# Start-up loads of the first layer: a separate semaphore for the identity matrix, and input row blocks issued three ahead from inside the first normalisation loop

A Trainium2 kernel in raw Bass, reviewed for correctness before it was run.

## The reference

~~~python
import math
import jax, jax.numpy as jnp
from jax import lax
import numpy as np
D_MODEL = 1024
BATCH = 1
SEQ = 1024
DEPTH = 2
N_MIXERS = 3
EPS = 1e-6
NEG_BIG = -1e30
POOL_WINDOWS = (2, 4, 8, 16)
POOL_WIDTH = 2 * D_MODEL
POOL_GROUP = POOL_WIDTH // len(POOL_WINDOWS)
ATT_GROUPS = ((128, 1), (512, 4), (2048, 16))
ATT_HEAD_DIM = 128
ATT_HEADS = D_MODEL // ATT_HEAD_DIM
ATT_WIDTH = ATT_HEADS * ATT_HEAD_DIM
ROPE_DIM = ATT_HEAD_DIM // 4
ROPE_THETA = 500000.0
RET_HEADS = 4
RET_QK_DIM = D_MODEL // RET_HEADS
RET_V_DIM = 2 * D_MODEL // RET_HEADS
RET_QK = RET_HEADS * RET_QK_DIM
RET_V = RET_HEADS * RET_V_DIM
RET_CHUNK = 128
RET_THETA = 10000.0
RET_DECAY_BASE = 5.0
N_POOL_LAYERS = len(range(0, DEPTH, N_MIXERS))
N_ATT_LAYERS = len(range(1, DEPTH, N_MIXERS))
N_RET_LAYERS = len(range(2, DEPTH, N_MIXERS))
kernel_name = "hybrid_pool_dilattn_retention_encoder"
F32 = jnp.float32
def rms_norm(x, w):
    x32 = x.astype(F32)
    y = x32 * lax.rsqrt(jnp.mean(x32 * x32, axis=-1, keepdims=True) + EPS)
    return (y * w.astype(F32)).astype(x.dtype)
def rotary(x, pos, rot_dim, theta):
    half = rot_dim // 2
    inv_freq = 1.0 / (theta ** (jnp.arange(half, dtype=F32) * 2.0 / rot_dim))
    ang = pos.astype(F32)[:, None] * inv_freq[None, :]
    cos = jnp.cos(ang)[None, :, None, :]
    sin = jnp.sin(ang)[None, :, None, :]
    xr = x[..., :rot_dim].astype(F32)
    x1, x2 = xr[..., :half], xr[..., half:]
    rot = jnp.concatenate([x1 * cos - x2 * sin, x2 * cos + x1 * sin], axis=-1).astype(x.dtype)
    return jnp.concatenate([rot, x[..., rot_dim:]], axis=-1)
def centred_window_mean(u, window):
    B, S, C = u.shape
    cs = jnp.concatenate([jnp.zeros((B, 1, C), F32), jnp.cumsum(u.astype(F32), axis=1)], axis=1)
    t = jnp.arange(S)
    lo = jnp.clip(t - window // 2, 0, S)
    hi = jnp.clip(t - window // 2 + window, 0, S)
    count = (hi - lo).astype(F32)
    return (cs[:, hi] - cs[:, lo]) / count[None, :, None]
def pool_mixer(h, w_in, w_group, scale, w_out):
    B, S, _ = h.shape
    proj = h @ w_in
    u, gate = proj[..., :POOL_WIDTH], proj[..., POOL_WIDTH:]
    ug = u.reshape(B, S, len(POOL_WINDOWS), POOL_GROUP)
    pooled = jnp.stack([centred_window_mean(ug[:, :, g], w) for g, w in enumerate(POOL_WINDOWS)], axis=2)
    diff = (pooled - ug.astype(F32)).astype(h.dtype)
    mixed = jnp.einsum('bsgc,gcd->bsgd', diff, w_group).reshape(B, S, POOL_WIDTH) * scale
    return (mixed * jax.nn.silu(gate)) @ w_out
def dilated_window_attention(q, k, v, dilation, n_side):
    B, S, H, Dh = q.shape
    blk = n_side
    seg = dilation * blk
    Sp = -(-S // seg) * seg
    nblk = Sp // seg
    def to_sub(t):
        t = jnp.pad(t, ((0, 0), (0, Sp - S), (0, 0), (0, 0)))
        return t.reshape(B, nblk, blk, dilation, H, Dh).transpose(0, 3, 1, 2, 4, 5)
    def band(t):
        tp = jnp.pad(t, ((0, 0), (0, 0), (1, 1), (0, 0), (0, 0), (0, 0)))
        return jnp.concatenate([tp[:, :, :-2], tp[:, :, 1:-1], tp[:, :, 2:]], axis=3)
    qb = to_sub(q)
    kw, vw = band(to_sub(k)), band(to_sub(v))
    r = jnp.arange(dilation)[:, None, None]
    bidx = jnp.arange(nblk)[None, :, None]
    c = jnp.arange(3 * blk)
    key_sub = (bidx - 1) * blk + c[None, None, :]
    key_pos = key_sub * dilation + r
    key_ok = (key_sub >= 0) & (key_pos < S)
    offs = c[None, :] - blk - jnp.arange(blk)[:, None]
    band_ok = jnp.abs(offs) <= n_side
    mask = key_ok[:, :, None, :] & band_ok[None, None]
    scores = jnp.einsum('brnqhe,brnkhe->brnhqk', qb, kw).astype(F32) * (Dh ** -0.5)
    scores = jnp.where(mask[None, :, :, None], scores, NEG_BIG)
    m = jnp.max(scores, axis=-1, keepdims=True)
    p = jnp.exp(scores - m)
    den = jnp.sum(p, axis=-1, keepdims=True)
    o = jnp.einsum('brnhqk,brnkhe->brnhqe', p, vw.astype(F32)) / den
    lse = (m + jnp.log(den))[..., 0]
    o = o.transpose(0, 2, 4, 1, 3, 5).reshape(B, Sp, H, Dh)[:, :S]
    lse = lse.transpose(0, 2, 4, 1, 3).reshape(B, Sp, H)[:, :S]
    return o, lse
def dilated_attention_mixer(h, w_in, q_norm, k_norm, w_out):
    B, S, _ = h.shape
    n_g = len(ATT_GROUPS)
    proj = h @ w_in
    qkv = proj[..., :3 * n_g * ATT_WIDTH].reshape(B, S, n_g, 3, ATT_HEADS, ATT_HEAD_DIM)
    gate = proj[..., 3 * n_g * ATT_WIDTH:]
    pos = jnp.arange(S)
    outs, lses = [], []
    for g, (window, dil) in enumerate(ATT_GROUPS):
        q = rotary(rms_norm(qkv[:, :, g, 0], q_norm[g]), pos, ROPE_DIM, ROPE_THETA)
        k = rotary(rms_norm(qkv[:, :, g, 1], k_norm[g]), pos, ROPE_DIM, ROPE_THETA)
        o, lse = dilated_window_attention(q, k, qkv[:, :, g, 2], dil, window // (2 * dil))
        outs.append(o)
        lses.append(lse)
    weights = jax.nn.softmax(jnp.stack(lses, axis=0), axis=0)
    o = jnp.einsum('gbsh,gbshe->bshe', weights, jnp.stack(outs, axis=0))
    y = o.reshape(B, S, ATT_WIDTH).astype(h.dtype) * jax.nn.silu(gate)
    return y @ w_out
def retention_scan(q, k, v, log_gamma, include_diag):
    B, S, H, dk = q.shape
    dv = v.shape[-1]
    C = RET_CHUNK
    N = S // C
    def chunks(t):
        return t.astype(F32).reshape(B, N, C, H, t.shape[-1]).transpose(1, 0, 3, 2, 4)
    qc, kc, vc = chunks(q), chunks(k), chunks(v)
    i = jnp.arange(C, dtype=F32)
    diff = i[:, None] - i[None, :]
    keep = (diff >= 0) if include_diag else (diff > 0)
    inner_decay = jnp.where(keep[None], jnp.exp(jnp.where(keep, diff, 0.0)[None] * log_gamma[:, None, None]), 0.0)
    q_decay = jnp.exp((i + 1.0)[None, :] * log_gamma[:, None])[..., None]
    k_decay = jnp.exp((C - 1.0 - i)[None, :] * log_gamma[:, None])[..., None]
    chunk_decay = jnp.exp(C * log_gamma)[:, None, None]
    def step(state, inp):
        qi, ki, vi = inp
        inner = jnp.einsum('bhqd,bhkd->bhqk', qi, ki) * inner_decay
        out = jnp.einsum('bhqk,bhkv->bhqv', inner, vi) + jnp.einsum('bhqd,bhdv->bhqv', qi * q_decay, state)
        state = state * chunk_decay + jnp.einsum('bhkd,bhkv->bhdv', ki * k_decay, vi)
        return state, out
    _, out = lax.scan(step, jnp.zeros((B, H, dk, dv), F32), (qc, kc, vc))
    return out.transpose(1, 0, 3, 2, 4).reshape(B, S, H, dv)
def retention_mixer(h, w_in, decay_exp, w_out):
    B, S, _ = h.shape
    proj = h @ w_in
    qf, kf, qb, kb, v, gate = jnp.split(proj, [RET_QK, 2 * RET_QK, 3 * RET_QK, 4 * RET_QK, 4 * RET_QK + RET_V], axis=-1)
    pos = jnp.arange(S)
    scale = RET_QK_DIM ** -0.5
    def rot(t):
        return rotary(t.reshape(B, S, RET_HEADS, RET_QK_DIM), pos, RET_QK_DIM, RET_THETA)
    vh = v.reshape(B, S, RET_HEADS, RET_V_DIM)
    log_gamma = jnp.log1p(-jnp.exp2(-decay_exp.astype(F32)))
    fwd = retention_scan(rot(qf), rot(kf) * scale, vh, log_gamma[0], True)
    bwd = retention_scan(rot(qb)[:, ::-1], (rot(kb) * scale)[:, ::-1], vh[:, ::-1], log_gamma[1], False)[:, ::-1]
    y = fwd + bwd
    y = y * lax.rsqrt(jnp.mean(y * y, axis=-1, keepdims=True) + EPS)
    y = y.reshape(B, S, RET_V).astype(h.dtype) * jax.nn.silu(gate)
    return y @ w_out
def setup_inputs(seed: int = 0) -> dict:
    key = jax.random.key(seed)
    ks = jax.random.split(key, 20)
    n_g = len(ATT_GROUPS)
    def dense(k, shape, fan_in):
        return jax.random.normal(k, shape, F32) * (fan_in ** -0.5)
    def gain(k, shape):
        return 1.0 + 0.02 * jax.random.normal(k, shape, F32)
    x = jax.random.normal(ks[0], (BATCH, SEQ, D_MODEL), F32)
    pool_norm = gain(ks[1], (N_POOL_LAYERS, D_MODEL))
    pool_w_in = dense(ks[2], (N_POOL_LAYERS, D_MODEL, 2 * POOL_WIDTH), D_MODEL)
    pool_w_group = dense(ks[3], (N_POOL_LAYERS, len(POOL_WINDOWS), POOL_GROUP, POOL_GROUP), POOL_GROUP)
    pool_scale = gain(ks[4], (N_POOL_LAYERS, POOL_WIDTH))
    pool_w_out = dense(ks[5], (N_POOL_LAYERS, POOL_WIDTH, D_MODEL), POOL_WIDTH)
    att_norm = gain(ks[6], (N_ATT_LAYERS, D_MODEL))
    att_w_in = dense(ks[7], (N_ATT_LAYERS, D_MODEL, 3 * n_g * ATT_WIDTH + ATT_WIDTH), D_MODEL)
    att_q_norm = gain(ks[8], (N_ATT_LAYERS, n_g, ATT_HEAD_DIM))
    att_k_norm = gain(ks[9], (N_ATT_LAYERS, n_g, ATT_HEAD_DIM))
    att_w_out = dense(ks[10], (N_ATT_LAYERS, ATT_WIDTH, D_MODEL), ATT_WIDTH)
    ret_norm = gain(ks[11], (N_RET_LAYERS, D_MODEL))
    ret_w_in = dense(ks[12], (N_RET_LAYERS, D_MODEL, 4 * RET_QK + 2 * RET_V), D_MODEL)
    ret_decay = (RET_DECAY_BASE + jnp.arange(RET_HEADS, dtype=F32))[None, None, :] \
        + 0.1 * jax.random.normal(ks[13], (N_RET_LAYERS, 2, RET_HEADS), F32)
    ret_w_out = dense(ks[14], (N_RET_LAYERS, RET_V, D_MODEL), RET_V)
    return {"x": x,
            "pool_norm": pool_norm, "pool_w_in": pool_w_in, "pool_w_group": pool_w_group,
            "pool_scale": pool_scale, "pool_w_out": pool_w_out,
            "att_norm": att_norm, "att_w_in": att_w_in, "att_q_norm": att_q_norm,
            "att_k_norm": att_k_norm, "att_w_out": att_w_out,
            "ret_norm": ret_norm, "ret_w_in": ret_w_in, "ret_decay": ret_decay, "ret_w_out": ret_w_out}
def reference(x, pool_norm, pool_w_in, pool_w_group, pool_scale, pool_w_out,
              att_norm, att_w_in, att_q_norm, att_k_norm, att_w_out,
              ret_norm, ret_w_in, ret_decay, ret_w_out):
    for layer in range(DEPTH):
        kind, idx = layer % N_MIXERS, layer // N_MIXERS
        if kind == 0:
            h = rms_norm(x, pool_norm[idx])
            x = x + pool_mixer(h, pool_w_in[idx], pool_w_group[idx], pool_scale[idx], pool_w_out[idx])
        elif kind == 1:
            h = rms_norm(x, att_norm[idx])
            x = x + dilated_attention_mixer(h, att_w_in[idx], att_q_norm[idx], att_k_norm[idx], att_w_out[idx])
        else:
            h = rms_norm(x, ret_norm[idx])
            x = x + retention_mixer(h, ret_w_in[idx], ret_decay[idx], ret_w_out[idx])
    return x
_drawn_inputs = setup_inputs
def setup_inputs(seed=0):
    import zlib
    import numpy as np
    out = dict(_drawn_inputs(seed))
    spreads = {}
    factors = {'pool_norm': 3.948,
     'pool_scale': 6.204,
     'att_norm': 8.0,
     'att_q_norm': 8.0,
     'att_k_norm': 8.0}
    for name, (base, spread) in spreads.items():
        noise = np.random.default_rng([zlib.crc32(name.encode()), seed]).standard_normal(out[name].shape)
        drawn = base * np.exp(spread * noise) if base else spread * noise
        out[name] = __import__('jax').numpy.asarray(drawn.astype(out[name].dtype))
    for name, factor in factors.items():
        out[name] = (out[name] * factor).astype(out[name].dtype)
    return out
~~~

## The kernel before

This version passed the check below.

Parts that the change does not touch are left out, as marked.

~~~python
from contextlib import ExitStack
import concourse.bass as bass
from concourse import mybir
F32 = mybir.dt.float32
F32R = mybir.dt.float32r
I32 = mybir.dt.int32
ALU = mybir.AluOpType
ACT = mybir.ActivationFunctionType
AX_X = mybir.AxisListType.X
P = 128
EPS = 1e-6
ROPE = 32
SIDE = 64
STRIDE = (1, 4, 8)
WINDOWS = (2, 4, 8, 16)
PAD = 8
def encoder_program(nc, x, pool_norm, pool_w_in, pool_w_group, pool_scale, pool_w_out, att_norm, att_w_in,
                    att_q_norm, att_k_norm, att_w_out, ident_d, mask0_d, mask1_d, mask2_d, cos_d, sin_d,
                    edge_d, out):
    T, D = x.shape[1], x.shape[2]
    TB, KD = T // P, D // P
    PW = pool_w_out.shape[1]
    NG = len(WINDOWS)
    GB = PW // NG // P
    HD = P
    H = D // HD
    NA = len(STRIDE)
    HALF = 4
    SCALE = float(HD) ** -0.5
    TPAD = T + SIDE
    KW = T + 2 * SIDE
    NCHUNK = (H // HALF) * NA
    Q, K, V = range(3)
    PARTS = (K, V, Q)
    x2 = x[0]
    out2 = out[0]
    w_in0, w_out0 = pool_w_in[0], pool_w_out[0]
    w_in1, w_out1 = att_w_in[0], att_w_out[0]
    x1_d = nc.dram_tensor("x1_spill", (T, D), F32, kind="Internal").ap()
    u_d = nc.dram_tensor("u_spill", (NA, H, P, T), F32, kind="Internal").ap()
    st_d = nc.dram_tensor("stat_spill", (NA, 2, H, T), F32, kind="Internal").ap()
    o_d = nc.dram_tensor("merged_spill", (H, P, T), F32, kind="Internal").ap()
    f_d = nc.dram_tensor("factor_spill", (NA, H, T), F32, kind="Internal").ap()
# ... lines 44 to 83 left out
    NU = len(units)
# ... lines 85 to 88 left out
    with ctx:
        def sb(name, shape, dt, stack=ctx):
            return stack.enter_context(nc.sbuf_tensor(name, shape, dt))
        sems = {}
        def sem(name):
            if name not in sems:
                sems[name] = ctx.enter_context(nc.semaphore(name))
# ... lines 96 to 98 left out
        raw = sb("raw", [P, RAW, 1024], F32)
        ident = sb("ident", [P, P], F32)
        zero = sb("zero", [P, 1], F32)
        edge = sb("edge", [P, NG, 2, 8], F32)
# ... lines 103 to 107 left out
        with ExitStack() as l0:
            diff = sb("diff", [P, 2, GB, T], F32R, l0)
            diffh, diffl = diff[:, 0], diff[:, 1]
            w0 = sb("w0", [P, R0, 2, 1024], F32R, l0)
            zh = sb("zh", [P, 2, T], F32R, l0)
            zl = sb("zl", [P, 2, T], F32R, l0)
            xs = sb("xs", [P, TB, D], F32, l0)
            bufU = sb("bufU", [P, T + 2 * PAD], F32, l0)
            bufS = sb("bufS", [P, T + 2 * PAD], F32, l0)
            bufG = sb("bufG", [P, T], F32, l0)
        with ExitStack() as l1:
            w1 = sb("w1", [P, R1, 2, 1024], F32R, l1)
            uf = sb("uf", [P, 6, 512], F32, l1)
            with ExitStack() as la:
                qn = sb("qn", [P, 2, HALF * HD], F32, la)
                mask0 = sb("mask0", [P, 3, 256], F32, la)
                mask1 = sb("mask1", [P, 2, 256], F32, la)
                mask2 = sb("mask2", [P, P], F32, la)
                cosb = sb("cosb", [P, NA, TB, ROPE], F32, la)
                sinb = sb("sinb", [P, NA, TB, ROPE], F32, la)
                cosw = sb("cosw", [P, TB, ROPE], F32, la)
                sinw = sb("sinw", [P, TB, ROPE], F32, la)
                wrow = sb("wrow", [P, 2 * NA, ROPE], F32, la)
                wcol = sb("wcol", [P, 2 * NA], F32, la)
                ropeA = sb("ropeA", [P, HALF, ROPE], F32, la)
                ropeB = sb("ropeB", [P, HALF, ROPE], F32, la)
                qss = sb("qss", [P, HALF], F32, la)
                qvar = sb("qvar", [P, HALF], F32, la)
                qtmp = sb("qtmp", [P, HALF], F32, la)
                qrstd = sb("qrstd", [P, HALF], F32, la)
                qT = sb("qT", [P, 2, HALF, P], F32, la)
                kT = sb("kT", [P, HALF, KW], F32, la)
                vv = sb("vv", [P, TB, HALF * HD], F32, la)
                uo = sb("uo", [P, 2, HALF, P], F32, la)
                pp = sb("pp", [P, 2, 256], F32, la)
                pt = sb("pt", [P, 2, 256], F32, la)
                stat = sb("stat", [P, 2, HALF, TB], F32, la)
                statT = sb("statT", [2 * HALF * TB, P], F32, la)
            with ExitStack() as ly:
                yh = sb("yh", [P, H, T], F32R, ly)
                yl = sb("yl", [P, H, T], F32R, ly)
                yo = sb("yo", [P, 2, 512], F32, ly)
            with ExitStack() as ly:
                gate = sb("gate", [P, H, T], F32, ly)
                mixed = sb("mixed", [P, H, T], F32, ly)
            fm = uf[0:HALF * TB, NA, 0:NA * P].rearrange("p (g c) -> p g c", g=NA)
            fden = uf[0:HALF * TB, NA + 1, 0:NA * P].rearrange("p (g c) -> p g c", g=NA)
            ftot = uf[0:HALF * TB, NA + 2, 0:P]
            uf2 = gate[:, H - 3:H, :].rearrange("p a (b c) -> p (a b) c", b=2)
        pair = [ctx.enter_context(nc.psum_tensor(f"pair{i}", [P, 1024], F32)) for i in range(4)]
        def bank(i):
            return pair[i // 2][:, 512 * (i % 2):512 * (i % 2) + 512]
        def wview(u, lo):
            src, k, n = units[u]
            t = w0 if u < UNITS0 else w1
            return t[:, slot(u), 1 if lo else 0, :].rearrange("p (k c) -> p k c", k=k)
        xin = [sem(f"xin{i}") for i in range(TB)]
        raw_in = [sem(f"raw_in{i}") for i in range(RAW)]
        w_hi, w_lo, w_used = sem("w_hi"), sem("w_lo"), sem("w_used")
        const_in, zero_set = sem("const_in"), sem("zero_set")
        nw_in = sem("nw_in")
        sq_done, xn_done = sem("sq_done"), sem("xn_done")
        xt_done, hhi_done, hlo_done, hpad_done = sem("xt_done"), sem("hhi_done"), sem("hlo_done"), sem("hpad_done")
        u_done, g_done, m_done, o_done = sem("u_done"), sem("g_done"), sem("m_done"), sem("o_done")
        u_copied, d_ready, dhi_done, diff_done = sem("u_copied"), sem("d_ready"), sem("dhi_done"), sem("diff_done")
        silu_done, z_ready, zhi_done, z_done, o_added = (sem("silu_done"), sem("z_ready"), sem("zhi_done"),
                                                         sem("z_done"), sem("o_added"))
        x1_out = sem("x1_out")
        acon_in, kpad_set, wcol_set = sem("acon_in"), sem("kpad_set"), sem("wcol_set")
        proj_done, qsq_done = sem("proj_done"), sem("qsq_done")
        qn_done, rope_done, qt_done, qkT_done, v_done = (sem("qn_done"), sem("rope_done"), sem("qt_done"),
                                                         sem("qkT_done"), sem("v_done"))
        s_done, masked, p_done, ptr_done, pt_ready, pv_done, u_evac = (
            sem("s_done"), sem("masked"), sem("p_done"), sem("ptr_done"), sem("pt_ready"), sem("pv_done"),
            sem("u_evac"))
        u_out = [sem("u_out0"), sem("u_out1")]
        stT_done, st_evac, st_out = sem("stT_done"), sem("st_evac"), sem("st_out")
        f_in, f_sub, f_exp, f_ready, f_out = sem("f_in"), sem("f_sub"), sem("f_exp"), sem("f_ready"), sem("f_out")
        uf_in, merged, o_out = [sem("uf_in0"), sem("uf_in1")], sem("merged"), sem("o_out")
        o_in = [sem(f"o_in{i}") for i in range(HALF)]
        yg_done, ysilu_done, y_ready, yhi_done, y_done = (sem("yg_done"), sem("ysilu_done"), sem("y_ready"),
                                                          sem("yhi_done"), sem("y_done"))
        z1_done, out_ready = sem("z1_done"), sem("out_ready")
        x1_in = [sem(f"x1_in{i}") for i in range(3)]
        out_sent = [sem(f"out_sent{i}") for i in range(3)]
        dve_step, act_step, pool_step = sem("dve_step"), sem("act_step"), sem("pool_step")
        jobs = []
        for g in range(NG):
            jobs.append(("U", g, 0))
            if g:
                jobs += [("O", g - 1, 1, tb) for tb in range(TB)]
            jobs += [("U", g, c) for c in range(1, GB)]
            jobs += [("G", g, 0), ("M", g, 0), ("G", g, 1), ("M", g, 1), ("G", g, 2)]
            jobs += [("O", g, 0, tb) for tb in range(TB)]
            jobs += [("M", g, 2), ("G", g, 3), ("M", g, 3)]
        jobs += [("O", NG - 1, 1, tb) for tb in range(TB)]
        pair_of = {j: n % 4 for n, j in enumerate(jobs)}
        for n, j in enumerate(jobs[-TB:]):
            pair_of[j] = n % 3
        users = [None] * 4
        before = {}
        for j in jobs:
            before[j] = users[pair_of[j]]
            users[pair_of[j]] = j
        before["x"] = users[3]
        def released(job):
            kind, g = job[0], job[1]
            if kind == "U":
                return d_ready, GB * g + job[2] + 1
            if kind == "G":
                return silu_done, GB * g + job[2] + 1
            if kind == "M":
                return z_ready, GB * g + job[2] + 1
            return o_added, 2 * TB * g + TB * job[2] + job[3] + 1
        key_of = {n: key for key, n in unit_of.items()}
        def unit_released(u):
            key = key_of[u]
# ... lines 225 to 259 left out
        FIRST = (0, 1, 3, 4, 5, 6, 7)
        LEAD = 5
# ... lines 262 to 270 left out
        NT = NCHUNK * 3 * TB
# ... lines 272 to 383 left out
                    load_factors(H + 1)
                    load_merge(H + 2)
                    load_merge(H + 3)
                elif key == ("Y", 6):
                    load_merge(H + 4)
                    load_merge(H + 5)
                elif key == ("Y", 7):
                    load_merge(H + 6)
                    load_merge(H + 7)
        @block.gpsimd
        def _(pool):
            nc.gpsimd.memset(zero[:, :], 0.0).then_inc(zero_set, 1)
            pool.wait_ge(zero_set, 1)
            for u in range(NU):
                pool.wait_ge(raw_in[u % RAW], 16 * (u // RAW + 1))
                if u < UNITS0:
                    if u >= R0:
                        pool.wait_ge(*unit_released(u - R0))
                elif u < UNITS0 + R1:
                    if u < UNITS0 + 4:
                        pool.wait_ge(m_done, GB * NG)
                    else:
                        pool.wait_ge(*unit_released(UNITS0 - 1))
                else:
                    pool.wait_ge(*unit_released(u - R1))
                w = w0 if u < UNITS0 else w1
                hi, lo = w[:, slot(u), 0, :], w[:, slot(u), 1, :]
                r = raw[:, u % RAW, :]
                nc.gpsimd.tensor_tensor(hi, r, zero[:, 0:1].to_broadcast([P, 1024]), ALU.add).then_inc(w_hi, 1)
                pool.wait_ge(w_hi, u + 1)
                nc.gpsimd.tensor_tensor(lo, r, hi.bitcast(F32), ALU.subtract).then_inc(w_lo, 1)
        @block.tensor
        def _(pe):
            def three(out, lh, ll, rh, rl, first, last):
                nc.tensor.matmul(out, lh, rh, start=first, stop=False)
                nc.tensor.matmul(out, lh, rl, start=False, stop=False)
                return nc.tensor.matmul(out, ll, rh, start=False, stop=last)
            def transpose_x(layer, tb):
                n = layer * TB + tb
                pe.wait_ge(xn_done, n + 1)
                if tb:
                    pe.wait_ge(hlo_done, n)
                elif layer:
                    pe.wait_ge(*released(before["x"]))
                buf = (bufU, bufS)[tb % 2]
                for kd in range(KD):
                    last = nc.tensor.transpose(pair[3][:, kd * P:kd * P + P], buf[:, kd * P:kd * P + P], ident[:, :])
                last.then_inc(xt_done, 1)
            def features_by_tokens(u, pr, kdn, rh, rl, col=0):
                wh, wl = wview(u, False), wview(u, True)
                for kd in range(kdn):
                    for hf in range(2):
                        last = three(pair[pr][:, 512 * hf:512 * hf + 512], wh[:, kd, col:col + P],
                                     wl[:, kd, col:col + P], rh(kd, hf), rl(kd, hf), kd == 0, kd == kdn - 1)
                return last
            def tok(t):
                return lambda kd, hf: t[:, kd, 512 * hf:512 * hf + 512]
            pe.wait_ge(const_in, 16 * 3)
            transpose_x(0, 0)
            transpose_x(0, 1)
            for q in range(4):
                quarter = slice(256 * q, 256 * q + 256)
                for c in range(3):
                    if c == 0:
                        pe.wait_ge(hlo_done, 2 * q + 2)
                    if q == 0:
                        pe.wait_ge(w_lo, c + 1)
                    wh, wl = wview(unit_of[("U", 0, c)], False), wview(unit_of[("U", 0, c)], True)
                    for kd in range(KD):
                        last = three(pair[c][:, quarter], wh[:, kd, :], wl[:, kd, :], hTh[:, kd, quarter],
                                     hTl[:, kd, quarter], kd == 0, kd == KD - 1)
                    if q == 3:
                        last.then_inc(u_done, 1)
                    elif c < 2:
                        transpose_x(0, 2 * q + 2 + c)
            X_AFTER = (3, 4, 6, 7)
            for n, job in enumerate(jobs):
                if n < 3:
                    continue
                if before[job]:
                    pe.wait_ge(*released(before[job]))
                kind, g = job[0], job[1]
                pr = pair_of[job]
                if kind in "UG":
                    u = unit_of[job]
                    pe.wait_ge(w_lo, u + 1)
                    last = features_by_tokens(u, pr, KD, tok(hTh), tok(hTl))
                    last.then_inc(u_done if kind == "U" else g_done, 1)
                elif kind == "M":
                    c = job[2]
                    u = unit_of[("M", g, c // 2)]
                    pe.wait_ge(w_lo, u + 1)
                    pe.wait_ge(diff_done, GB * (g + 1))
                    last = features_by_tokens(u, pr, GB, tok(diffh), tok(diffl), P * (c % 2))
                    last.then_inc(m_done, 1)
                else:
                    po, tb = job[2], job[3]
                    us = [unit_of[("O", g, po, i)] for i in range(2)]
                    if tb == 0:
                        pe.wait_ge(w_lo, us[1] + 1)
                        pe.wait_ge(z_done, GB * g + 2 * po + 2)
                    for i in range(2):
                        for hf in range(2):
                            last = three(pair[pr][:, 512 * hf:512 * hf + 512], zh[:, i, P * tb:P * tb + P],
                                         zl[:, i, P * tb:P * tb + P], wview(us[i], False)[:, 0, 512 * hf:512 * hf + 512],
                                         wview(us[i], True)[:, 0, 512 * hf:512 * hf + 512], i == 0, i == 1)
                    last.then_inc(o_done, 1)
                    if (g, po) == (NG - 1, 1) and tb in X_AFTER:
                        transpose_x(1, X_AFTER.index(tb))
            def project(t, i):
                c, part, b = tile_at(t)
                u = unit_of[("A", c, part, i)]
                if i == 0 and t == TB:
                    pe.wait_ge(hpad_done, 2)
                if i == 0 and bank_before(t) >= 0:
# ... lines 499 to 513 left out
            def transpose_qk(t):
# ... lines 515 to 519 left out
                for h in range(HALF):
                    last = nc.tensor.transpose(bank(2)[:, P * h:P * h + P], qn[:, n % 2, P * h:P * h + P], ident[:, :])
                last.then_inc(qt_done, 1)
            def scores(n):
# ... lines 524 to 530 left out
            def transpose_p(n):
# ... lines 532 to 535 left out
                for i in range(key_cols(c % NA, b)[1] // P):
                    last = nc.tensor.transpose(bank(3 + n % 2)[:, P * i:P * i + P], pp[:, n % 2, P * i:P * i + P],
                                               ident[:, :])
                last.then_inc(ptr_done, 1)
            def values(n):
# ... lines 541 to 557 left out
            for t in range(TB // 2, NT + 3):
# ... lines 559 to 571 left out
                if attended(t) is None and attended(t - 1) is not None:
                    pe.wait_ge(qkT_done, qk_number(*tile_at(min(t - 2, NT - 1))) + 1)
                    nc.tensor.transpose(bank(2)[0:2 * HALF * TB, 0:P],
                                        stat[:, :, :, :].rearrange("p s h b -> p (s h b)"),
                                        ident[:, :]).then_inc(stT_done, 1)
                    pe.wait_ge(st_evac, attended(t - 1) // TB + 1)
                if 1 <= t <= NT and tile_at(t - 1)[1] == Q:
# ... lines 579 to 602 left out
                            hh = 2 * i + k
                            if n == 0:
                                pe.wait_ge(y_done, 2 * hh + 1)
                            last = three(bank(n % 2), yh[:, hh, P * tb:P * tb + P], yl[:, hh, P * tb:P * tb + P],
                                         wview(u, False)[:, k, :], wview(u, True)[:, k, :], hh == 0, hh == H - 1)
                        if tb == TB - 1 and i < 3:
                            last.then_inc(w_used, 1)
                    last.then_inc(z1_done, 1)
        @block.vector
        def _(dve):
            steps = [0]
            def link(ins):
                steps[0] += 1
                ins.then_inc(dve_step, 1)
                dve.wait_ge(dve_step, steps[0])
            def root_guess(v, y):
                link(nc.vector.tensor_scalar(y.bitcast(I32), v.bitcast(I32), -0.5, float(0x5F3759DF),
                                             ALU.mult, ALU.add))
            def newton(v, t, y, steps):
                for _ in range(steps):
                    link(nc.vector.scalar_tensor_tensor(out=t, in0=y, scalar=-0.5, in1=y, op0=ALU.mult, op1=ALU.mult))
                    link(nc.vector.tensor_tensor(t, t, v, ALU.mult))
                    link(nc.vector.scalar_tensor_tensor(out=y, in0=t, scalar=1.5, in1=y, op0=ALU.add, op1=ALU.mult))
            def add_out(g, po, tbs=range(TB)):
                for tb in tbs:
                    n = 2 * TB * g + TB * po + tb
                    dve.wait_ge(o_done, n + 1)
                    nc.vector.tensor_tensor(xs[:, tb, :], pair[pair_of[("O", g, po, tb)]][:, :], xs[:, tb, :],
                                            ALU.add).then_inc(o_added, 1)
            def norm_x(layer):
                def lows(tb):
                    n = layer * TB + tb
                    dve.wait_ge(hhi_done, n + 1)
                    nc.vector.tensor_tensor(hTl[:, :, P * tb:P * tb + P],
                                            pair[3][:, :].rearrange("p (k c) -> p k c", k=KD),
                                            hTh[:, :, P * tb:P * tb + P].bitcast(F32), ALU.subtract).then_inc(hlo_done, 1)
                for tb in range(TB):
                    n = layer * TB + tb
                    if layer:
                        add_out(NG - 1, 1, ((0,), (1,), (2, 3), (4, 5), (6, 7), (), (), ())[tb])
                    if tb == 0:
                        dve.wait_ge(nw_in, 16 * (layer + 1))
                    dve.wait_ge(sq_done, n + 1)
                    c = slice(tb, tb + 1)
                    link(nc.vector.tensor_scalar(var[:, c], ss[:, c], 1.0 / D, EPS, ALU.mult, ALU.add))
                    root_guess(var[:, c], rstd[:, c])
                    newton(var[:, c], tmp[:, c], rstd[:, c], 3)
                    buf = (bufU, bufS)[tb % 2]
                    nc.vector.scalar_tensor_tensor(out=buf[:, 0:D], in0=xs[:, tb, :], scalar=rstd[:, c],
                                                   in1=bufG[:, :], op0=ALU.mult, op1=ALU.mult).then_inc(xn_done, 1)
                    if tb >= 1:
                        lows(tb - 1)
                lows(TB - 1)
                if layer == 1:
                    dve.wait_ge(hlo_done, TB + 1)
                    nc.vector.tensor_copy(hTl[:, :, T:TPAD], hTl[:, :, 0:SIDE].bitcast(F32)).then_inc(hpad_done, 1)
            norm_x(0)
            dve.wait_ge(const_in, 16 * 3)
            def pool_block(g, c):
                n = GB * g + c
                w = WINDOWS[g]
                dve.wait_ge(u_copied, n + 1)
                src, dst, k = bufU, bufS, 1
                while k < w:
                    ext = w // 2 - k
                    lo, num = PAD - ext, T + 2 * ext
                    s = max(k // 2, 1)
                    a, b = (-1, 0) if k == 1 else (-s, s)
                    link(nc.vector.tensor_tensor(dst[:, lo:lo + num], src[:, lo + a:lo + a + num],
                                                 src[:, lo + b:lo + b + num], ALU.add))
                    src, dst, k = dst, src, 2 * k
                ends = src[:, PAD:PAD + T].rearrange("p (a b) -> p a b", b=8)[:, 0:TB * 16:TB * 16 - 1, :]
                link(nc.vector.tensor_tensor(ends, ends, edge[:, g, :, :], ALU.mult))
                mid = src[:, PAD:PAD + T]
                nc.vector.scalar_tensor_tensor(out=mid, in0=mid, scalar=1.0 / w, in1=pair[pair_of[("U", g, c)]][:, :],
                                               op0=ALU.mult, op1=ALU.subtract).then_inc(d_ready, 1)
                dve.wait_ge(dhi_done, n + 1)
                nc.vector.tensor_tensor(diffl[:, c, :], mid, diffh[:, c, :].bitcast(F32),
                                        ALU.subtract).then_inc(diff_done, 1)
                if w >= 8:
                    link(nc.vector.memset(bufU[:, 0:PAD], 0.0))
                    link(nc.vector.memset(bufU[:, PAD + T:], 0.0))
            def z_block(g, c):
                n = GB * g + c
                dve.wait_ge(silu_done, n + 1)
                dve.wait_ge(m_done, n + 1)
                nc.vector.scalar_tensor_tensor(out=bufG[:, :], in0=pair[pair_of[("M", g, c)]][:, :],
                                               scalar=pscale[:, n:n + 1], in1=bufG[:, :], op0=ALU.mult,
                                               op1=ALU.mult).then_inc(z_ready, 1)
                dve.wait_ge(zhi_done, n + 1)
                nc.vector.tensor_tensor(zl[:, c % 2, :], bufG[:, :], zh[:, c % 2, :].bitcast(F32),
                                        ALU.subtract).then_inc(z_done, 1)
            dve.wait_ge(xt_done, TB)
            link(nc.vector.memset(bufU[:, 0:PAD], 0.0))
            link(nc.vector.memset(bufU[:, PAD + T:], 0.0))
            for g in range(NG):
                pool_block(g, 0)
                if g:
                    add_out(g - 1, 1)
                for c in range(1, GB):
                    pool_block(g, c)
                z_block(g, 0)
                z_block(g, 1)
                add_out(g, 0)
                z_block(g, 2)
                z_block(g, 3)
            norm_x(1)
            dve.wait_ge(x1_out, 16 * TB)
            dve.wait_ge(acon_in, 16 * 9)
            dve.wait_ge(xn_done, 2 * TB)
            nc.vector.memset(kT[:, :, 0:SIDE], 0.0).then_inc(kpad_set, 1)
            nc.vector.memset(kT[:, :, SIDE + T:], 0.0).then_inc(kpad_set, 1)
            nc.vector.memset(wcol[0:ROPE, :], 1.0).then_inc(wcol_set, 1)
            def fold(g, part):
                i = NA * (part == K) + g
# ... lines 718 to 801 left out
                link(op)
                h, hf = m // 2, m % 2
                out = uf[:, 0, :] if m < H else mixed[:, h, 512 * hf:512 * hf + 512]
                link(nc.vector.tensor_tensor(buf[:, NA, :], buf[:, NA, :], buf[:, NA + 1, :], ALU.add))
                nc.vector.tensor_tensor(out, buf[:, NA, :], buf[:, NA + 2, :], ALU.add).then_inc(merged, 1)
            for t in range(NT + 3):
                c, part, b = tile_at(t - 1) if 1 <= t <= NT else (0, V, 1)
                stages = []
                if part != V:
                    if b == 0:
                        fold(c % NA, part)
                    stages = [mean_square, inverse_root, norm_and_rotate]
                for i, (s, tp, pv) in enumerate(slots(t)):
                    if s is not None:
                        row_max(s)
                    if tp is not None:
                        take_pt(tp)
                    if i < len(stages):
                        stages[i](t - 1)
                if t == factor_step:
                    factors(0)
                if t in merge_at:
                    merge(merge_at[t])
            factors(1)
            dve.wait_ge(pv_done, NCHUNK * TB * HALF)
            dve.wait_ge(st_out, 16 * 2 * NCHUNK)
            for i in range(2):
                dve.wait_ge(u_out[i], 16 * NCHUNK * TB // 2)
            for h in range(H):
                if h < HALF:
                    merge(H + 2 * h)
                    merge(H + 2 * h + 1)
                    dve.wait_ge(o_in[h], 16)
                else:
                    dve.wait_ge(merged, 2 * h + 2)
                dve.wait_ge(ysilu_done, h + 1)
                if h:
                    dve.wait_ge(y_done, 2 * h)
                for hf in range(2):
                    half_ = slice(512 * hf, 512 * hf + 512)
                    nc.vector.tensor_tensor(yo[:, hf, :], mixed[:, h, half_], gate[:, h, half_],
                                            ALU.mult).then_inc(y_ready, 1)
                for hf in range(2):
                    half_ = slice(512 * hf, 512 * hf + 512)
                    dve.wait_ge(yhi_done, 2 * h + hf + 1)
                    nc.vector.tensor_tensor(yl[:, h, half_], yo[:, hf, :], yh[:, h, half_].bitcast(F32),
                                            ALU.subtract).then_inc(y_done, 1)
            for n in range(2 * TB):
                dve.wait_ge(x1_in[n % 3], 16 * (n // 3 + 1))
                dve.wait_ge(z1_done, n + 1)
                s = n % 3
                nc.vector.tensor_tensor(uf[:, s, :], bank(n % 2), uf[:, s, :], ALU.add).then_inc(out_ready, 1)
        @block.scalar
        def _(act):
            steps = [0]
            act.dma_start(xs[:, 0, :], x2[0:P, :]).then_inc(xin[0], 16)
            act.dma_start(bufG[:, :], pool_norm[0:1, :].to_broadcast([P, D])).then_inc(nw_in, 16)
            act.dma_start(ident[:, :], ident_d).then_inc(const_in, 16)
            for tb in range(1, TB):
                act.dma_start(xs[:, tb, :], x2[P * tb:P * tb + P, :]).then_inc(xin[tb], 16)
            act.dma_start(pscale[:, :], pool_scale[0].rearrange("(c p) -> p c", p=P),
                          allow_slow_non_contiguous=True).then_inc(const_in, 16)
            act.dma_start(edge[:, :, :, :].rearrange("p g a b -> p (g a b)"),
                          edge_d.to_broadcast([P, NG * 16])).then_inc(const_in, 16)
            def load_tables():
                act.dma_start(cosb[:, :, :, :], cos_d.rearrange("g (b p) e -> p g b e", p=P)).then_inc(acon_in, 16)
                act.dma_start(sinb[:, :, :, :], sin_d.rearrange("g (b p) e -> p g b e", p=P)).then_inc(acon_in, 16)
                wr = wrow[:, :, :].rearrange("p (k g) e -> p k g e", k=2)
                wc = wcol[ROPE:P, :].rearrange("p (k g) -> p k g", k=2)
                for k, w in enumerate((att_q_norm, att_k_norm)):
                    act.dma_start(wr[:, k], w[0:1, :, 0:ROPE].to_broadcast([P, NA, ROPE])).then_inc(acon_in, 16)
                    act.dma_start(wc[:, k], w[0, :, ROPE:HD].rearrange("g e -> e g"),
                                  allow_slow_non_contiguous=True).then_inc(acon_in, 16)
                act.dma_start(mask0[:, :, :], mask0_d.rearrange("m p c -> p m c")).then_inc(acon_in, 16)
                act.dma_start(mask1[:, :, :], mask1_d.rearrange("m p c -> p m c")).then_inc(acon_in, 16)
                act.dma_start(mask2[:, :], mask2_d).then_inc(acon_in, 16)
            def norm_x(layer):
                def highs(tb):
                    n = layer * TB + tb
                    act.wait_ge(xt_done, n + 1)
                    nc.scalar.activation(hTh[:, :, P * tb:P * tb + P],
                                         pair[3][:, :].rearrange("p (k c) -> p k c", k=KD),
                                         ACT.Copy).then_inc(hhi_done, 1)
                for tb in range(TB):
                    n = layer * TB + tb
                    if layer == 0:
                        act.wait_ge(xin[tb], 16)
                    else:
                        act.wait_ge(o_added, 2 * TB * NG - TB + tb + 1)
                        act.dma_start(x1_d[P * tb:P * tb + P, :], xs[:, tb, :]).then_inc(x1_out, 16)
                        if tb == 5:
                            act.wait_ge(o_added, 2 * TB * NG)
                            load_tables()
                    if tb >= 2:
                        act.wait_ge(xt_done, n - 1)
                    buf = (bufU, bufS)[tb % 2]
                    nc.scalar.activation(buf[:, 0:D], xs[:, tb, :], ACT.Square,
                                         accum_out=ss[:, tb:tb + 1]).then_inc(sq_done, 1)
                    if tb >= 1:
                        highs(tb - 1)
                highs(TB - 1)
                if layer == 1:
                    act.wait_ge(hhi_done, TB + 1)
                    nc.scalar.activation(hTh[:, :, T:TPAD], hTh[:, :, 0:SIDE].bitcast(F32),
                                         ACT.Copy).then_inc(hpad_done, 1)
            norm_x(0)
            for g in range(NG):
                for c in range(GB):
                    n = GB * g + c
                    act.wait_ge(u_done, n + 1)
                    if n == 0:
                        act.wait_ge(xt_done, TB)
                    else:
                        act.wait_ge(diff_done, n)
                    nc.scalar.activation(bufU[:, PAD:PAD + T], pair[pair_of[("U", g, c)]][:, :],
                                         ACT.Copy).then_inc(u_copied, 1)
                    act.wait_ge(d_ready, n + 1)
                    if g:
                        act.wait_ge(m_done, GB * g)
                    fin = bufU if g % 2 else bufS
                    nc.scalar.activation(diffh[:, c, :], fin[:, PAD:PAD + T], ACT.Copy).then_inc(dhi_done, 1)
                for c in range(GB):
                    n = GB * g + c
                    act.wait_ge(g_done, n + 1)
                    if n == 0:
                        act.wait_ge(xn_done, TB)
                    else:
                        act.wait_ge(z_done, n)
                    nc.scalar.activation(bufG[:, :], pair[pair_of[("G", g, c)]][:, :], ACT.Silu).then_inc(silu_done, 1)
                    act.wait_ge(z_ready, n + 1)
                    if n >= 2:
                        act.wait_ge(o_done, 2 * TB * ((n - 2) // GB) + TB * ((n - 2) % GB // 2) + TB)
                    nc.scalar.activation(zh[:, c % 2, :], bufG[:, :], ACT.Copy).then_inc(zhi_done, 1)
            act.wait_ge(z_done, GB * NG)
            act.dma_start(bufG[:, :], att_norm[0:1, :].to_broadcast([P, D])).then_inc(nw_in, 16)
            norm_x(1)
            act.wait_ge(x1_out, 16 * TB)
            act.wait_ge(acon_in, 16 * 9)
            act.wait_ge(wcol_set, 1)
            act.wait_ge(kpad_set, 2)
            def square(t):
                n = qk_number(*tile_at(t))
                act.wait_ge(proj_done, t + 1)
                if n >= 2:
                    act.wait_ge(qt_done, n - 1)
# ... lines 947 to 1050 left out
_INS = ["x", "pool_norm", "pool_w_in", "pool_w_group", "pool_scale", "pool_w_out", "att_norm", "att_w_in",
        "att_q_norm", "att_k_norm", "att_w_out"]
def shape_constants(T):
    import numpy as np
    neg = np.float32(-1e30)
    ident = np.eye(P, dtype=np.float32)
    q, c = np.arange(P)[:, None], np.arange(256)[None, :]
    band = (c - q >= 0) & (c - q <= 2 * SIDE)
# ... lines 1059 to 1073 left out
    cos, sin = (np.stack([a[o] for o in order]) for a in (cos, sin))
    return {"ident": ident, "mask0": masks[0], "mask1": masks[1], "mask2": masks[2],
            "cos": np.concatenate([cos, cos], 2), "sin": np.concatenate([-sin, sin], 2),
            "edge": edge.reshape(1, -1)}
def kernel(**inputs):
# ... lines 1079 to 1085 left out
    for name, a in given.items():
        arrays[f"in_{name}_dram"] = a
        args.append(nc.dram_tensor(f"in_{name}_dram", a.shape, mybir.dt.from_np(a.dtype), kind="ExternalInput").ap())
    shape = inputs["x"].shape
    args.append(nc.dram_tensor("out_dram", shape, F32, kind="ExternalOutput").ap())
# ... lines 1091 to 1094 left out
~~~

## The change

The tensor engine needs only the identity matrix to begin transposing, so that load gets its own semaphore and the start no longer waits for the pool scale and edge tables. The vector engine waits for those two tables where it first uses them. The scalar engine queues only the first three row blocks of the input up front and issues each later block three trips ahead inside the first normalisation loop, so that the small constant loads and the first weights do not sit behind the whole input.

~~~diff
--- before.py
+++ after.py
@@ -163,9 +163,9 @@
             return t[:, slot(u), 1 if lo else 0, :].rearrange("p (k c) -> p k c", k=k)
         xin = [sem(f"xin{i}") for i in range(TB)]
         raw_in = [sem(f"raw_in{i}") for i in range(RAW)]
         w_hi, w_lo, w_used = sem("w_hi"), sem("w_lo"), sem("w_used")
-        const_in, zero_set = sem("const_in"), sem("zero_set")
+        const_in, ident_in, zero_set = sem("const_in"), sem("ident_in"), sem("zero_set")
         nw_in = sem("nw_in")
         sq_done, xn_done = sem("sq_done"), sem("xn_done")
         xt_done, hhi_done, hlo_done, hpad_done = sem("xt_done"), sem("hhi_done"), sem("hlo_done"), sem("hpad_done")
         u_done, g_done, m_done, o_done = sem("u_done"), sem("g_done"), sem("m_done"), sem("o_done")
@@ -437,9 +437,9 @@
                                      wl[:, kd, col:col + P], rh(kd, hf), rl(kd, hf), kd == 0, kd == kdn - 1)
                 return last
             def tok(t):
                 return lambda kd, hf: t[:, kd, 512 * hf:512 * hf + 512]
-            pe.wait_ge(const_in, 16 * 3)
+            pe.wait_ge(ident_in, 16)
             transpose_x(0, 0)
             transpose_x(0, 1)
             for q in range(4):
                 quarter = slice(256 * q, 256 * q + 256)
@@ -656,9 +656,9 @@
                 if layer == 1:
                     dve.wait_ge(hlo_done, TB + 1)
                     nc.vector.tensor_copy(hTl[:, :, T:TPAD], hTl[:, :, 0:SIDE].bitcast(F32)).then_inc(hpad_done, 1)
             norm_x(0)
-            dve.wait_ge(const_in, 16 * 3)
+            dve.wait_ge(const_in, 16 * 2)
             def pool_block(g, c):
                 n = GB * g + c
                 w = WINDOWS[g]
                 dve.wait_ge(u_copied, n + 1)
@@ -855,10 +855,10 @@
         def _(act):
             steps = [0]
             act.dma_start(xs[:, 0, :], x2[0:P, :]).then_inc(xin[0], 16)
             act.dma_start(bufG[:, :], pool_norm[0:1, :].to_broadcast([P, D])).then_inc(nw_in, 16)
-            act.dma_start(ident[:, :], ident_d).then_inc(const_in, 16)
-            for tb in range(1, TB):
+            act.dma_start(ident[:, :], ident_d).then_inc(ident_in, 16)
+            for tb in range(1, 3):
                 act.dma_start(xs[:, tb, :], x2[P * tb:P * tb + P, :]).then_inc(xin[tb], 16)
             act.dma_start(pscale[:, :], pool_scale[0].rearrange("(c p) -> p c", p=P),
                           allow_slow_non_contiguous=True).then_inc(const_in, 16)
             act.dma_start(edge[:, :, :, :].rearrange("p g a b -> p (g a b)"),
@@ -885,8 +885,10 @@
                 for tb in range(TB):
                     n = layer * TB + tb
                     if layer == 0:
                         act.wait_ge(xin[tb], 16)
+                        if tb + 3 < TB:
+                            act.dma_start(xs[:, tb + 3, :], x2[P * (tb + 3):P * (tb + 4), :]).then_inc(xin[tb + 3], 16)
                     else:
                         act.wait_ge(o_added, 2 * TB * NG - TB + tb + 1)
                         act.dma_start(x1_d[P * tb:P * tb + P, :], xs[:, tb, :]).then_inc(x1_out, 16)
                         if tb == 5:
~~~

## The check

The check is the build for the chip, then a run in the instruction-level simulator with its race detector on. The run must end, and the outputs must be finite and agree with the reference within bounds. The ways it can end:

A. it passes
B. a data race: two accesses to the same memory (SBUF, PSUM or DRAM) that nothing orders, a PSUM bank conflict among them
C. a semaphore race: a wait that different increments can meet, or an increment or clear that is not ordered with a wait and can change what the wait sees
D. deadlock or hang: instructions wait on each other for ever, whether the build finds the cycle, the simulator stops, or the run times out
E. NaN or inf turns up in an output or on the way
F. wrong values: finite, but they differ from the reference by more than the check allows
G. a read of memory that was never written or still holds another tile's data, or an access out of bounds
H. the build refuses the kernel: no space, an operand or instruction that the hardware rules do not allow, or a check of the builder such as low-precision accumulation
I. the chip stops the program with an error

## The review, before the run

**Constant counts.** `const_in` used to collect three loads: ident, pscale and edge. Ident now goes to `ident_in`, so two loads of 16 remain on `const_in`, for a total of 32.
- The vector engine waits `const_in, 16 * 2`, which is the full total. No partial sum from one load plus pieces of the other can meet it.
- The tensor engine waits `ident_in, 16`, and a single load feeds that semaphore, so the value 16 means the whole matrix has landed.
- No visible wait still asks for `16 * 3`. One left behind would never be met.

**Who relied on the old PE wait.** `ident` appears only as an operand of `nc.tensor.transpose`, and the tensor engine issues all of those after its own wait. `pscale` is read in `z_block` and `edge` in `pool_block`. Both run on the vector engine after `dve.wait_ge(const_in, 16 * 2)`. No visible scalar or Pool instruction reads either table, so no ordering passed through the tensor engine is lost.

**Coverage of xs.** `for tb in range(1, 3)` together with the first load issues blocks 0, 1 and 2. Inside the loop, `if tb + 3 < TB` with TB = 8 holds for tb = 0 to 4 and issues blocks 3 to 7. Each block is loaded exactly once, and the source slice `P * (tb + 3):P * (tb + 4)` is 128 rows and matches its slot. The branch is under `layer == 0`, so layer 1 does not reload over the residual.

**Ordering on xs.** Every block has its own slice and its own `xin[tb]`, so loads in flight do not share a semaphore.
- The scalar engine's Square of block tb follows `act.wait_ge(xin[tb], 16)`.
- The vector engine reads `xs[:, tb, :]` after `sq_done` n+1, which that Square increments.
- `add_out` writes xs much later on the same vector queue.
- No slot is reused during the load, so no write-after-read hazard arises.

**Deadlock through the late issue.** This is the real new dependence. Block 7 is issued in trip 4, after `highs(2)` in trip 3 has waited for `xt_done` 3.
- Transpose 2 sits on the tensor engine behind `hlo_done` 2 and `w_lo` 1, inside q = 0, c = 0.
- `hlo_done` 2 needs blocks 0 and 1, plus `highs(1)`, which runs in trip 2 and needs block 2. All three are queued up front.
- `w_lo` 1 to 3 need `raw_in` and the Pool split. Those units are the first in the ring, and the Pool code for them waits on nothing from xs.
- Later quarters follow the same pattern. q = 1 needs `hlo_done` 4, hence `highs(3)` in trip 4, hence block 4, issued in trip 1. q = 3 needs `hlo_done` 8, hence block 7, issued in trip 4, whose own needs end at transpose 2. The chain always runs backwards, so there is no cycle.

**Other points.**
- `bufG` still receives `pool_norm` under `nw_in`, unchanged.
- The `bufU`/`bufS` alternation still uses `act.wait_ge(xt_done, n - 1)`.
- `pair[3]` reuse is untouched: `transpose_x` still waits for `hlo_done` n.
- One more semaphore brings the visible list to around a hundred, below the 256 the Trainium skill's overview gives.
- Shapes, dtypes, SBUF space and arithmetic are unchanged, so numerics match the passing version.

**Least trusted place.** The sync engine's block is mostly left out. If it held the first weight loads back on a late `xin`, such as block 7, the new issue order would close a cycle. A hidden wait on `const_in` at 48 would also hang. The visible Pool and tensor code gives no sign of either, and the omitted regions are stated to be untouched by the change.

Chances: A 94%, B 2%, C 1%, D 2%, E 0.2%, F 0.3%, G 0.3%, H 0.1%, I 0.1%.

Forecast: A

## The result

The version passed the check.

## Which parts matter

Each of these was run through the same check:

- the change without its part at lines 441 to 441 (from `pe.wait_ge(const_in, 16 * 3)`) of the kernel before: deadlocked ("DeadlockException: Deadlock detected! / simulate(): machine quiescent with 20 timeline(s) still parked — deadlock: /   core 0 I-11360: parked on SemWait { wait: SyncWait { sync_type: semaphore, id: 120, ant_name: Some("hhi_done"), wait_mode: sem_ge_imm, wait_value: Some(1), wait_reg: None }, receive_overhead_ns: 7 }")
- the change without its part at lines 859 to 860 (from `act.dma_start(ident[:, :], ident_d).then_inc(const_in, 16)`) of the kernel before: failed with a data race ("RaceCondition: Single-core race (core 0) / WRITE(xs) without proper synchronization with prior op WRITE(xs) that updates xin3 to 16, but this WRITE only waited on xin3 >= 0. Both are SDMA packets (numbered per (queue, engine) ring, over the whole run, in the order their producers registered them): prior is packets on HWDGE queue of Activation (qActDynamicHW) engines 0,1,2,3,4,5,6,7,8,9,10,11,12,13,14,15 (#5 on engine 0); current is packets on HWDGE queue of Activation (qActDynamicHW) engines 0,1,2,3,4,5,6,7,8,9,10,11,12,13,14,15 (#12 on engine 0): same r")

## Why

The change passes because each half of the split kept its producer and consumer counts equal, and because each row block of `xs` still has exactly one load. Two runs with a part left out show the changed tensor-engine wait and the single load per block at work.

**Identity.** The load now ends in `.then_inc(ident_in, 16)`, and the tensor engine begins with `pe.wait_ge(ident_in, 16)`. One load feeds that semaphore, so 16 means the whole matrix has landed. The first run restored the old `pe.wait_ge(const_in, 16 * 3)` with everything else changed. Only pscale and edge then add to `const_in`, so it stops at 32 and the wait for 48 never ends.

In code order, that wait stands before `transpose_x(0, 0)`, which gives `xt_done` 1. On the scalar engine, `highs(0)` is called in trip 1 and waits for `xt_done` 1 before it gives `hhi_done` 1. On the vector engine, `lows(0)` is called in trip 1 and waits for `hhi_done` 1. The reported parked wait on `hhi_done` at 1 matches that last link. The tensor engine is the root, and the vector engine is the end of the chain.

**Tables.** `edge` is first read in `pool_block` and `pscale` in `z_block`, both after `dve.wait_ge(const_in, 16 * 2)` in the vector queue. Two loads of 16 make 32, the full total, so no part of one load can stand in for the other. If that wait had stayed at 48, it could not have been met (not run). If the identity load had stayed on `const_in`, identity and one table together could have met 32 (not run to that point).

**One load per row block.** Blocks 0 to 2 go out up front. `if tb + 3 < TB` holds for tb = 0 to 4 and issues blocks 3 to 7. The second run restored the two old lines, so the identity load incremented `const_in` again and the up-front loop again ran to TB. Block 3 was then loaded up front and again in trip 0, with no wait on `xin3` between the two writes.

The detector names this pair: the prior write updates xin3 to 16, and the current write waited only on xin3 >= 0. Its numbers #5 and #12 fit the queue order counted from zero. Block 0, `bufG`, ident, blocks 1 and 2, then block 3 is #5. Blocks 4 to 7, pscale and edge follow, and the repeat of block 3 is #12. That same variant also leaves `ident_in` without an increment, so the tensor engine would have waited for ever, but the race was reported first.

**Late issue.** Block 7 is issued in trip 4, after `highs(2)` in trip 3 has waited for `xt_done` 3. Transpose 2 stands on the tensor engine after the matmuls of q = 0, c = 0, behind `hlo_done` 2. `highs(1)` gives the high part for that in trip 2, and of the row blocks it needs 0 to 2, which are queued before the loop. Later quarters need later blocks, each issued three trips earlier, so no visible wait leads forward to a load not yet issued. Without the in-loop load, trip 3 would wait on `xin[3]` for ever (not run).

**Not settled.** No run removed the vector wait change or the in-loop load alone. The time gained at the start is not shown. The lines that issue the weight loads are left out; the pass shows that they close no cycle with the late row blocks, not that they wait on none of them.

## On a chip

A simulator pass does not show that the loads land on a chip in the order or at the time modelled. The waits do not depend on that order: the Trainium skill's page "DMA: Bandwidth & Descriptors" says that only the full 16 means all data of a load has landed, and each changed wait asks for the full total of its semaphore. Whether the start is faster on a chip rests on nothing shown.

## The review in hindsight

The forecast was right. The step that decided it was the constant count: "Ident now goes to `ident_in`, so two loads of 16 remain on `const_in`, for a total of 32", joined with "No visible wait still asks for `16 * 3`. One left behind would never be met." The first run with a part left out is that case. "Each block is loaded exactly once" closed the other risk, and the second run shows what a double load gives.

The deadlock trace through trips 2 to 4 was worked out with the right trip numbers.

One step was thin. "One more semaphore brings the visible list to around a hundred, below the 256" compares a count of names with the hardware total, as if every number were free. The deadlock message gives `hhi_done` the id 120, although 18 semaphores come before it in the visible code apart from the `RAW` entries of `raw_in`. Numbering may therefore not start at zero. The build passed, so the conclusion stands, but the margin may be smaller than the count suggests.

## What to carry to other kernels

When one load moves from a shared semaphore to its own, recount every wait on the old semaphore as well as the new one: a wait left at the old total can deadlock, as the run with the old tensor-engine wait did. When loads move from an up-front loop into a later loop, add up the index ranges of both loops. An index in both can give two unordered writes to the same bytes, as the run with the old up-front loop did. Then trace the last late load back to what its issuing engine has already waited for.
